# One hybrid layer: gated chunked recurrence, softmax attention and a gated MLP

A Trainium2 kernel in Tile, and a series of changes to it. Each change is traced through the code, then its result is given.

Python generators (dense projections, four recurrent heads, attention, MLP) are woven by `Weave`, whose time estimates decide only the order in which instructions are traced. Tensor-engine work is issued in that traced order through `stamp_issue_order_token`; the other engines and DMAs are ordered by data dependences on tiles, by slots, and by the `after` edges. SBUF and PSUM tiles come from tagged rings, such as the two-slot "t2" ring that `ot`, `rT`, `oT` and several others share. Fp32 operands of large products are split into `hi` and `lo` and multiplied in three terms. Intermediate results pass through DRAM tiles: `odram` carries head outputs, `ddram` carries reciprocal softmax sums, `ndram` carries the second norm, and `mixer` carries the attention output except that of the last group.

## The inputs

The reference program's inputs, by name, type and shape:

~~~text
x: float32 [1, 1024, 1024]
norm1_w: float32 [1, 1024]
w_in: float32 [1, 1024, 3592]
conv_qkv_w: float32 [1, 4, 1536]
a_log: float32 [1, 4]
dt_bias: float32 [1, 4]
gdn_norm_w: float32 [1, 128]
w_out: float32 [1, 1024, 1024]
norm2_w: float32 [1, 1024]
w_up: float32 [1, 1024, 5632]
ffn_conv_w: float32 [1, 3, 5632]
w_down: float32 [1, 2816, 1024]
final_norm_w: float32 [1024]
~~~

## The kernel

This version passes the check below. Parts that the changes do not touch are left out, as marked.

~~~python
import numpy as np
from contextlib import ExitStack
import concourse.bass as bass
import concourse.tile as tile
from concourse import mybir
F32 = mybir.dt.float32
F32R = mybir.dt.float32r
AF = mybir.ActivationFunctionType
OP = mybir.AluOpType
AX = mybir.AxisListType
PSUM = bass.MemoryType.PSUM
DRAM = bass.MemoryType.DRAM
P = 128
S = 1024
KT = 8
H = 4
NCH = 8
FT = 22
NEG = -1.0e30
APART = 0.5
KSLACK = 1.0
EPS = 1e-6
SLOTS = {"kT": 2, "kU": 2, "dv": 2, "dw": 2, "kt": 4, "uy": 5, "qa": 4, "ev": 2, "go": 2, "Xa": 7, "Xb": 9}
TURNS = {"kT*": ("kT", "kU"), "dv*": ("dv", "dw"), "X": ("Xa",) * 7 + ("Xb",) * 9}
HTAGS = ("kU", "kU", "dw", "dw", "kt", "kt", "kt", "kt", "uy", "uy", "uy", "uy", "uy", "qa", "qa", "qa", "qa",
# ... lines 26 to 28 left out
PTAGS = ("Xb",) * 9 + ("Xa",) * 2
TOKEN = "pe"
SLACK = 3.0
HOP = 0.5
ASLACK = 1.2
MSLACK = 1.5
PSLACK = 0.5
TSLACK = -1.0, -1.1
SSLACK = -1.0
URGENT = 400
VISITS = ((("a0",),), (("a1", "b0"),), (("a2", "b1"), ("c0",)), (("a3", "b2"), ("c1", "d0")),
          (("b3",), ("c2", "d1")), (("c3", "d2"),), (("d3",),))
VISITS = [[[(s[0], int(s[1])) for s in run] for run in visit] for visit in VISITS]
DENSE = ([("k", 3), ("V", 0), ("V", 1)] + [(c, h) for h in range(4) for c in "qv"]
         + [("a", p, i) for p in range(4) for i in range(2)] + [("z", h) for h in range(4)])
class Weave:
    def __init__(self):
        self.pe = 0.0
        self.free = {}
        self.ready = {}
        self.made = {}
        self.used = {}
        self.rings = {}
        self.streams = []
        self.done = set()
    def add(self, level, gen):
        self.streams.append([self.pe, level, len(self.streams), gen])
    def slot(self, tile, tag, bufs):
        ring = self.rings.setdefault(tag, [])
        name = tile.tensor.name
        self.ready[name] = self.used.get(ring[-bufs], 0.0) if len(ring) >= bufs else 0.0
        ring.append(name)
        return tile
    def slot_free(self, tag, bufs):
        ring = self.rings.get(tag, [])
        return self.used.get(ring[-bufs], 0.0) - self.pe if len(ring) >= bufs else 0.0
    def account(self, engine, us, outs, ins, lag):
        names = [a.tensor.name for a in outs + ins]
        free = max(self.free.get(engine, 0.0), self.pe)
        t = max([free] + [d.get(n, 0.0) for n in names for d in (self.ready, self.made)]) + us
        self.free[engine] = free + us
        for n in names:
            self.used[n] = max(self.used.get(n, 0.0), t + lag)
        for a in outs:
            self.ready[a.tensor.name] = t + lag
    def product(self, us, out, *ins):
        names = [a.tensor.name for a in ins] + [out.tensor.name]
        self.pe = max([self.pe] + [self.ready.get(n, 0.0) for n in names]) + us
        for n in names:
            self.used[n] = max(self.used.get(n, 0.0), self.pe + 0.25)
        self.made[out.tensor.name] = self.pe + 0.25
    def need(self, *tiles, slack=0.0):
        return max([0.0] + [self.ready.get(t.tensor.name, 0.0) for t in tiles]) - self.pe + slack
    def until(self, name):
        while name not in self.done:
            yield 0.3
# ... lines 85 to 101 left out
class Engine:
    def __init__(self, wv, eng, name, fixed, per, lag=0.28, first=None):
        self.args = wv, eng, name, fixed, per, lag, first
    def __getattr__(self, op):
        wv, eng, name, fixed, per, lag, first = self.args
        def call(*a, **kw):
            aps = [x for x in a + tuple(kw.values()) if hasattr(x, "tensor")]
            acc = [kw["accum_out"]] if "accum_out" in kw else []
            n = float(np.prod(aps[0].shape[1:]))
            us = 0.3 + 0.165 * n if kw.get("op") == OP.pow else fixed + per * n
            if "func" not in kw and acc and name == "scalar" and a[2] == AF.Square:
                us += 0.15
            wv.account(name, us, aps[:1] + acc, aps[1:], lag)
            if first is None:
                return getattr(eng, op)(*a, **kw)
            with first(offset=URGENT):
                return getattr(eng, op)(*a, **kw)
        return call
def hybrid_layer(tc, I, out):
    nc = tc.nc
    wv = Weave()
    ve = Engine(wv, nc.vector, "vector", 0.07, 0.00105)
    ac = Engine(wv, nc.scalar, "scalar", 0.12, 0.00085)
    uv = Engine(wv, nc.vector, "vector", 0.07, 0.00105, first=tc.high_priority)
    ua = Engine(wv, nc.scalar, "scalar", 0.12, 0.00085, first=tc.high_priority)
    po_ = Engine(wv, nc.gpsimd, "gpsimd", 0.15, 0.0021)
    sy = Engine(wv, nc.sync, "sync", 0.05, 0.00142, 2.2)
    sq = Engine(wv, nc.sync, "small", 0.05, 0.00036, 0.4)
    sa = Engine(wv, nc.scalar, "actq", 0.05, 0.00142, 2.2)
    es = ExitStack()
    cp = es.enter_context(tc.tile_pool(name="cp", bufs=1))
    wp = es.enter_context(tc.tile_pool(name="wp", bufs=1))
    lp = es.enter_context(tc.tile_pool(name="lp", bufs=1))
    sp = es.enter_context(tc.tile_pool(name="sp", bufs=1))
    pp_ = es.enter_context(tc.tile_pool(name="pp", bufs=2, space=PSUM))
    dp = es.enter_context(tc.tile_pool(name="dp", bufs=1, space=DRAM))
    def tile_(pool, shape, dt, name, tag, bufs):
        return wv.slot(pool.tile(list(shape), dt, name=name, tag=tag, bufs=bufs), tag, bufs)
    turns = {}
    def A(name, tag, dt=F32, shape=(P, 1024)):
        if tag in TURNS:
            i = turns[tag] = turns.get(tag, -1) + 1
            tag = TURNS[tag][i % len(TURNS[tag])]
        return tile_(lp, shape, dt, name, tag, SLOTS[tag])
    def X(name, dt=F32R):
        return A(name, "X", dt)
    def const(name, shape, src=None):
        t = cp.tile(list(shape), F32, name=name)
        if src is not None:
            sy.dma_start(t, src)
        return t
    order = mybir.DependencyInfo(mybir.DependencyClass.NoSync, mybir.DependencyReason.DATA)
    def after(inst, anchor, reason="keeps a slot free until it is needed"):
        tc.add_manual_dep(inst.ins, anchor.ins.name, order, reason=reason)
    def mm(dst, lhs, rhs, us, start=True, stop=True, **kw):
        tc.stamp_issue_order_token(nc.tensor.matmul(dst, lhs, rhs, start=start, stop=stop, **kw).ins, TOKEN)
        wv.product(us, dst, lhs, rhs)
    def tp(dst, src, idt=None, us=0.11):
        tc.stamp_issue_order_token(nc.tensor.transpose(dst, src, ident if idt is None else idt).ins, TOKEN)
        wv.product(us, dst, src)
    def mm3(dst, lhs, rhs, first, last, **kw):
        us = 0.2135 * rhs[0].shape[-1] / 512
        mm(dst, lhs[0], rhs[0], us, first, False, **kw)
        mm(dst, lhs[0], rhs[1], us, False, False, **kw)
        mm(dst, lhs[1], rhs[0], us, False, last, **kw)
    last = {}
    def split(src, hi, lo):
        last["whi"] = ac.activation(hi, src, AF.Copy)
        return ve.tensor_tensor(lo, src, hi.bitcast(F32), op=OP.subtract)
    def raw_weight(src, n=1024):
        st = tile_(wp, [P, n], F32, "wst", "wst", 2)
        sy.dma_start(st, src)
        return st
    def weight(src, n=1024, st=None, spare=False):
        if st is None:
            st = raw_weight(src, n)
# ... lines 178 to 185 left out
    def wk_by_halves(src):
        st = raw_weight(src)
        hi = tile_(wp, [P, 1024], F32R, "whi", "whi", 2)
        lo = tile_(wp, [P, 1024], F32R, "wlo", "wlo", 2)
        for h in range(2):
            sl = half(h)
            ua.activation(hi[:, sl], st[:, sl], AF.Copy)
            uv.tensor_tensor(lo[:, sl], st[:, sl], hi[:, sl].bitcast(F32), op=OP.subtract)
        return [t.rearrange("p (k m) -> p k m", k=KT) for t in (hi, lo)]
    def wk(src, st=None):
        return [t.rearrange("p (k m) -> p k m", k=KT) for t in weight(src, st=st)]
    n1 = const("n1", [P, KT])
    sa.dma_start(n1, I["n1"])
    mhalf = const("mhalf", [P, NCH])
    ve.memset(mhalf, -0.5)
    phalf = const("phalf", [P, NCH])
    ve.memset(phalf, 0.5)
    def rsqrt(dst, src, n):
        po_.tensor_tensor(dst, src, mhalf[:, :n], op=OP.pow)
    mixer = dp.tile([8, P, S], F32, name="mixer")
    mdram = dp.tile([H, 32, 1024], F32, name="mdram")
    gdram = dp.tile([NCH * H, P], F32, name="gdram")
    xdram = dp.tile([H, 32, 1024], F32, name="xdram")
    xtdram = dp.tile([H, 32, 1024], F32, name="xtdram")
    apark = dp.tile([4, 2, P, S], F32, name="apark")
    vpark = dp.tile([S, 512], F32, name="vpark")
    qpark = dp.tile([H, P, S], F32, name="qpark")
    atpark = dp.tile([H, P, S], F32, name="atpark")
    ddram = dp.tile([7, 8, P], F32, name="ddram")
    ndram = dp.tile([S], F32, name="ndram")
    odram = dp.tile([H, 32, 4 * S], F32, name="odram")
    xpark = dp.tile([KT, P, S], F32, name="xpark")
    upark = dp.tile([FT, P, S], F32, name="upark")
    def bank(tag, name="ps"):
        return tile_(pp_, (P, 512), F32, name, tag, 2)
    def next_bank(tag, *tiles, slack=0.0):
        while max(wv.need(*tiles), wv.slot_free(tag, 2)) + slack > 1e-3:
            yield max(wv.need(*tiles), wv.slot_free(tag, 2)) + slack
        return bank(tag)
    def half(i):
        return slice(i * 512, i * 512 + 512)
    def v8(t):
        return t.rearrange("p (c t) -> p c t", c=NCH)
    warm = tile_(sp, [P, P], F32, "warm", "r1", 1)
    ve.memset(warm, 1.0)
    xs, xts = [], []
    acc = A("acc", "go")
    wk0 = []
    def split_x(xt, k, sl):
        hi, lo = xs[k]
        inst = ua.activation(hi[:, sl], xt[:, sl], AF.Copy, scale=n1[:, k:k + 1])
        if k == 0:
            after(inst, his[0] if sl.start else whis[0], "in the order of arrival")
        if k == 1:
            after(inst, whis[1], "the weights come first")
        his[k:] = [inst]
        lo_of[0] = uv.scalar_tensor_tensor(lo[:, sl], xt[:, sl], n1[:, k:k + 1], hi[:, sl].bitcast(F32), op0=OP.mult,
                                           op1=OP.subtract)
    def split_first(src, hi, lo):
        whis.append(ua.activation(hi, src, AF.Copy))
        if len(whis) == 3:
            after(whis[2], his[1], "in the order of arrival")
        return uv.tensor_tensor(lo, src, hi.bitcast(F32), op=OP.subtract)
    his, los, lo_of, sqs, whis = [], [], [None], [], []
    def square(k, hi, lo):
        sq = A("sq", "qa")
        late = "the products wait for the splits first"
        after(ac.activation(sq, xts[k], AF.Square), hi, late)
        sqs.append(sq)
        if k == 1:
            after(ve.tensor_tensor(acc, sqs[0], sq, op=OP.add), lo, late)
        elif k > 1:
            after(ve.tensor_tensor(acc, acc, sq, op=OP.add), lo, late)
# ... lines 259 to 312 left out
    pst = [bank(t) for t in ("hf", "asc", "ch") for _ in range(2)]
    def first():
        for k in range(KT):
            w = wk0[k // 2]
# ... lines 317 to 357 left out
    beta = sp.tile([P, NCH, H], F32, name="beta")
    gc = sp.tile([P, NCH, H], F32, name="gc")
    ngam = sp.tile([P, NCH, H], F32, name="ngam")
    ngc = sp.tile([P, NCH, H], F32, name="ngc")
    def gates():
# ... lines 363 to 377 left out
        ba = sp.tile([P, NCH, 8], F32, name="ba")
# ... lines 379 to 383 left out
        zt = sp.tile([P, NCH, H], F32, name="zt")
        ve.tensor_tensor(zt, ba[:, :, H:], dtb[:, None, :].to_broadcast([P, NCH, H]), op=OP.add)
        az = sp.tile([P, NCH, H], F32, name="az")
# ... lines 387 to 390 left out
        ea = sp.tile([P, H], F32, name="ea")
        ac.activation(ea, alog, AF.Exp)
        g = sp.tile([P, NCH, H], F32, name="g")
# ... lines 394 to 406 left out
        wv.done.add("gates")
    def scaled(pair, name, by_class=False, tag="ev", t=None, hs=(0, 1)):
        if t is None:
            t = A(name, tag)
# ... lines 411 to 420 left out
    kends = {}
    def conv_silu(xr, j, name, tag):
        y = A(name, tag)
        ac.activation(y, xr, AF.Copy, scale=gcw[:, j, 3:4])
# ... lines 425 to 435 left out
        return y
    def silu2(xr, name):
        y = A(name, "ev")
        ac.activation(y, xr, AF.Tanh, scale=0.5)
        ve.scalar_tensor_tensor(y, y, 1.0, xr, op0=OP.add, op1=OP.mult)
        return y
    def small(name, bufs=2):
        return tile_(sp, (P, NCH), F32, name, name, bufs)
    G = [dict() for _ in range(H)]
    T = {}
    gated = {}
    def first_keys():
        xr = [scaled(pst[2 * h:2 * h + 2], "xr", tag=("ev", "ev", "qa")[h]) for h in range(3)]
        for h in range(3):
            T["k", h] = conv_silu(xr[h], 4 + h, "kT", "kT*")
            wv.add(3, kprep(h))
            yield wv.need(T["k", h])
    def dense():
# ... lines 454 to 467 left out
        def take():
            w = nxt.pop()
            i = place[0] = place[0] + 1
            if i < len(srcs):
                nxt.append(weight(None, st=raw.pop(), spare=i >= 17))
            if i + 1 < len(srcs):
                raw.append(raw_weight(srcs[i + 1]))
            return w
# ... lines 476 to 493 left out
        for i, col in enumerate(DENSE):
# ... lines 495 to 502 left out
            for hh in range(2):
                pt = bank("hf")
                yield wv.need(pt, *w)
                for k in range(KT):
                    mm3(pt, [t[:, k, :] for t in w], [t[:, half(hh)] for t in xs[k]], k == 0, k == KT - 1)
                    yield 0.0
                pair.append(pt)
                if hh == 0:
                    xr = A("aqkv" if kind == "a" else "xr", "go" if kind == "k" else "ev")
                scaled(pair, "xr", kind == "a", t=xr, hs=(hh,))
            if kind == "k":
                T["k", h] = conv_silu(xr, 4 + h, "kT", "kT*")
                wv.add(3, kprep(h))
            elif kind == "q":
                q = conv_silu(xr, h, "qT", "qa")
                wv.add(4, qprep(h, q))
            elif kind == "v":
                v = conv_silu(xr, 8 + h, "vT", "qa")
                wv.add(4, vprep(h, v))
            elif kind == "z":
                og = gated[h] = A("og", "kT*")
                of = odram[h].rearrange("j (c a t) -> a j c t", c=NCH, a=4)
                for a in range(4):
                    sq.dma_start(v8(og)[32 * a:32 * a + 32], of[a])
                ve.scalar_tensor_tensor(og, og, gw2, silu2(xr, "zz"), op0=OP.mult, op1=OP.mult)
            else:
                sy.dma_start(apark[h, col[2]], xr)
                wv.done.add(col)
        wv.done.add("dense")
    def tokens(src, dst, scale=None, ss=None):
        for hh in range(2):
            pt = yield from next_bank("atr", src)
            for c in range(4):
                i = 4 * hh + c
                tp(pt[:, c * P:(c + 1) * P], src[:, i * P:(i + 1) * P])
            if dst is not None and scale is None:
                ua.activation(dst[:, half(hh)], pt, AF.Copy)
            for c in range(4):
                i = 4 * hh + c
                if scale is not None:
                    ua.activation(dst[:, i * P:(i + 1) * P], pt[:, c * P:(c + 1) * P], AF.Copy,
                                         scale=scale[:, i:i + 1])
                if ss is not None:
                    sq = tile_(sp, [P, P], F32, "sq", ("osq", "w2", "w3", "r2", "r3", "w1", "r1", "w0")[i], 1)
                    ua.activation(sq, pt[:, c * P:(c + 1) * P], AF.Square, accum_out=ss[:, i:i + 1])
        return dst
    def kprep(h):
# ... lines 550 to 562 left out
        def decays():
            for c in range(NCH):
                inst = ac.activation(v8(dec)[:, c, :], v8(dec)[:, c, :], AF.Exp, bias=ngc[:, c, h:h + 1])
                after(inst, kends[h][0], late)
                if h:
                    after(inst, last["whi"], "products wait for the weights first")
        if h == 0:
            decays()
# ... lines 571 to 631 left out
    def vprep(h, vT):
        yield from wv.until(("q", h))
        yield wv.need(vT, slack=SLACK)
        G[h]["vtok"] = yield from tokens(vT, A("vtok", ("dv", "dw")[h % 2]), G[h]["nk"])
        wv.done.add(("v", h))
# ... lines 637 to 678 left out
        def v3(b, n):
            return b[:, :NCH * n].rearrange("p (c j) -> p c j", c=NCH)
        def step_a(h, c, o):
            for a, b in halves:
                mm(o[b, c, :], yts[h][a, c, b], x64[h][a, c, 0:32], 0.016)
        def step_b(h, c, o):
            for a, b in halves:
                mm(o[a, c, :], w1[h][b, c, :], yts[h][b, c, b], 0.016)
            b = halves[0][1]
            mm(o[b, c, :], yts[h][b, c, b], w1[h][b, c, :], 0.016)
        def step_c(h, c, o):
            mm(o[up, c, :], yts[h][lo, c, up], x64[h][lo, c, :], 0.076)
        def step_d(h, c, o):
            mm(o[lo, c, :], w2[h][up, c, :], yts[h][up, c, up], 0.076)
        def move_a(h, o):
            w = w1[h] = tile_(sp, [P, NCH, 32], F32, "w1", "t2", 2)
            ac.activation(w[halves[0][1]], o[halves[0][1]], AF.Copy)
            ve.tensor_copy(w[halves[1][1]], o[halves[1][1]])
        def move_b(h, o):
            for a, b in halves:
                ac.activation(yts[h][a, :, b], o[a], AF.Copy, scale=-1.0)
            ve.tensor_scalar(x64[h][32:64, :, 0:32], o[32:64], -1.0, None, op0=OP.mult)
        def move_c(h, o):
            w = w2[h] = tile_(sp, [P, NCH, 64], F32, "w2", "t2", 2)
            ac.activation(w[up], o[up], AF.Copy)
        def move_d(h, o):
            ve.tensor_scalar(yts[h][lo, :, up], o[lo], -1.0, None, op0=OP.mult)
            G[h]["yt"] = yts[h]
            wv.done.add(("m", h))
# ... lines 708 to 724 left out
    def chain_load(h, s):
        t = A("qat", "go" if s == 1 and h < 2 else "qa", shape=(P, 2, 512))
        sy.dma_start(t[:, 0, :], qpark[h][:, half(s)])
        sy.dma_start(t[:, 1, :], atpark[h][:, half(s)])
        return t
    ct = []
    def chain(h):
# ... lines 732 to 744 left out
        for c in range(NCH):
# ... lines 746 to 777 left out
            yield wv.need(w, qa, slack=HOP)
            po = yield from next_bank("atr")
            if c:
                mm(po[:, P:2 * P], qT, st, 0.215)
            mm(po[:, :P], at, w, 0.215)
            ua.activation(vtok[:, cs], po[:, :P], AF.Copy, scale=rq[:, c:c + 1])
            if c:
                uv.scalar_tensor_tensor(vtok[:, cs], po[:, P:2 * P], gq[:, c:c + 1], vtok[:, cs], op0=OP.mult,
                                        op1=OP.add)
            if c < NCH - 1:
                st = sn
            osq = tile_(sp, [P, P], F32, "osq", "osq", 1)
            ua.activation(osq, vtok[:, cs], AF.Square, accum_out=ms[:, c:c + 1])
            wv.done.add(("c", h, c))
        ve.tensor_scalar(ms, ms, 1.0 / 128, EPS, op0=OP.mult, op1=OP.add)
        rsqrt(ms, ms, NCH)
        po_.tensor_tensor(v8(vtok), v8(vtok), ms[:, :, None].to_broadcast([P, NCH, P]), op=OP.mult)
        wv.add(1, finish(h, vtok))
    def finish(h, osb):
        for i in (2, 3):
            yield from wv.until(("c", i, NCH - 1))
        yield wv.need(osb)
        for hh in range(2):
            yield 0.3
            ot = tile_(sp, [P, 512], F32, "ot", "t2", 2)
            for c in range(4):
                ve.transpose(ot[:, c * P:c * P + P], osb[:, (4 * hh + c) * P:(4 * hh + c + 1) * P])
            to = odram[h].rearrange("j (f b i) -> b j f i", f=32, b=4)[:, :, 16 * hh:16 * hh + 16]
            for b in range(4):
                sq.dma_start(to[b], ot[32 * b:32 * b + 32].rearrange("p (f i) -> p f i", i=32))
        wv.done.add(("o", h))
    def by_block(t):
        return t.rearrange("p (n c u) -> p n c u", n=NCH, c=4)
    def att_load(pi):
        qT, kT = [A(nm, "uy") for nm in ("qT", "kT")]
        for i, t in enumerate((qT, kT)):
            sy.dma_start(t, apark[pi, i])
        vn, vc = A("vn", "kt"), A("vc", "kt")
        cols = slice(pi * P, (pi + 1) * P)
        by_class = vpark.rearrange("(n u c) d -> c u n d", n=NCH, c=4)
        for c in range(4):
            sy.dma_start(v8(vn)[32 * c:32 * c + 32], by_class[c][:, :, cols])
        rows = vpark.rearrange("(b p c) d -> b p c d", b=2, c=4)
        for b in range(2):
            sy.dma_start(vc.rearrange("p (b c d) -> p b c d", b=2, c=4)[:, b], rows[b][:, :, cols])
        return qT, kT, vn, vc
    HALVES = (slice(0, 64), slice(64, 128))
    def attention():
# ... lines 826 to 838 left out
        def scores(pair, slack):
            for it, tag in zip(pair, ("asc", "atr")):
                n = it["n"]
                it["k0"] = max(n - 1, 0) * P
                it["near"] = (n + 1) * P - it["k0"]
                it["far"] = max(n - 1, 0) * 32
                it["wd"] = it["far"] + it["near"]
                it["ps"] = [bank(tag) for _ in range(2)]
            yield wv.need(*pair[0]["ps"], slack=slack)
            yield wv.need(pair[0]["q"], pair[0]["k"])
            for it in pair:
                n, k0, far, wd = it["n"], it["k0"], it["far"], it["wd"]
                for e, er in enumerate(HALVES):
                    mm(it["ps"][e][:, far:wd], it["q"][er, n * P:(n + 1) * P], it["k"][er, k0:k0 + wd - far],
                       0.00085 * (wd - far))
            for it in pair:
                n, far = it["n"], it["far"]
                for c in range(4 if far else 0):
                    o = slice(32 * c, 32 * c + 32)
                    for e, er in enumerate(HALVES):
                        mm(it["ps"][e][o, :far].rearrange("p (n u) -> p n u", u=32),
                           it["q"][er, n * P + 32 * c:n * P + 32 * c + 32], by_block(it["k"])[er, :far // 32, c, :],
                           0.00022 * far, tile_position=(64 * e, 32 * c))
                softmax(it)
        def softmax(it):
            pss, wd = it.pop("ps"), it["wd"]
            sm = it["sm"] = A("sm", "dv*", shape=(P, 2, 512))
            mx = tile_(sp, [P, 4], F32, "mx", "mx", 4)
            mn, den = mx[:, :2], mx[:, 2:]
            for e in range(2):
                uv.tensor_tensor_reduce(out=sm[:, e, :wd], in0=pss[e][:, :wd], in1=mk[:, 448 - wd:], scale=-0.125,
                                        scalar=-NEG, op0=OP.add, op1=OP.min, accum_out=mn[:, e:e + 1])
            for e in range(2):
                ua.activation(sm[:, e, :wd], sm[:, e, :wd], AF.Exp, bias=mn[:, e:e + 1], scale=-1.0,
                              accum_out=den[:, e:e + 1])
            it["den"] = den
        def ready_to_turn(pair):
            return max(wv.need(it["sm"], slack=t) for it, t in zip(pair, TSLACK))
        def turn(pair):
            pts = A("pt", "dv*", shape=(P, 2, 2, 256))
            for b, (it, tag) in enumerate(zip(pair, ("asc", "atr"))):
                sm, near, far, u, den = it["sm"], it["near"], it["far"], it["u"], it["den"]
                nn, nf = near // P, -(-far // P)
                pt = it["pt"] = pts[:, b]
                pps = [bank(tag) for _ in range(2)]
                pvs = [pp.rearrange("p (e i t) -> p e i t", e=2, t=64) for pp in pps]
                for e in range(2):
                    for i in range(nn + nf):
                        o = far + i * P if i < nn else (i - nn) * P
                        for pv, rr in zip(pvs, HALVES):
                            tp(pv[:, e, i, :], sm[rr, e, o:o + P], ident[rr, rr], 0.055)
                copies = uv.tensor_copy, lambda dst, src: ua.activation(dst, src, AF.Copy)
                for pv, rr, copy in zip(pvs, HALVES, copies):
                    copy(pt.rearrange("p e (i t) -> p e i t", t=P)[:, :, :nn, rr], pv[:, :, :nn, :])
                    for i in range(nf):
                        rows = min(it["far"] - i * P, P)
                        copy(it["pb"][i][:rows, :, u, rr], pv[:rows, :, nn + i, :])
                g = it["g"]
                if g["n"] < 7:
                    uv.reciprocal(dns[g["n"] % 2][:, 2 * u:2 * u + 2], den)
                    continue
                rd = it["rd"] = tile_(sp, [P, P], F32, "rd", ("r0", "r1", "w0", "w1")[u], 1)
                uv.reciprocal(den, den)
                po_.tensor_copy(rd.rearrange("p (e d) -> p e d", e=2), den[:, :, None].to_broadcast([P, 2, 64]))
        def rows_out(pair):
            g = pair[0]["g"]
            if g["n"] < 7 and pair[1]["u"] == 3:
                dt = tile_(sp, [P, 32], F32, "dt", "dt", 2)
                ve.transpose(dt, dns[g["n"] % 2])
                to = ddram[g["n"]]
                for b in range(4):
                    sq.dma_start(to[:, 32 * b:32 * b + 32], dt[32 * b:32 * b + 8, :])
                rT = g["rT"] = tile_(sp, [P, 512], F32, "rT", "t2", 2)
                for e, er in enumerate(HALVES):
                    src = to.rearrange("(u e) t -> e u t", e=2)[e]
                    sq.dma_start(rT[er].rearrange("p (u t) -> p u t", u=4),
                                 bass.AP(tensor=src.tensor, offset=src.offset, ap=[[0, 64]] + list(src.ap)))
        def spread(pair):
            g = pair[0]["g"]
            if g["n"] < 7:
                return
            yield wv.need(g["rb"], *[it["rd"] for it in pair])
            for it in pair:
                tp(g["rb"][:, it["u"] * P:(it["u"] + 1) * P], it["rd"])
            if pair[1]["u"] == 3:
                g["rT"] = tile_(sp, [P, 512], F32, "rT", "t2", 2)
                ac.activation(g["rT"], g["rb"], AF.Copy)
        def values(pair):
            po = pair[0]["g"]["po"]
            yield wv.need(po, pair[0]["pt"], slack=-PSLACK)
            for it in pair:
                u = it["u"]
                for i in range(it["near"] // P):
                    for e, er in enumerate(HALVES):
                        mm(po[er, u * P:(u + 1) * P], v8(it["vn"])[:, it["k0"] // P + i, er],
                           it["pt"][:, e, i * P:(i + 1) * P], 0.11, u == 0 and i == 0, False, skip_group_check=True)
        def merge_classes(g):
            vcv = g["vc"].rearrange("p (b c d) -> p b c d", b=2, c=4)
            po, hh = g["po"], g["hh"]
            yield wv.need(*g["pb"], slack=-PSLACK)
            parts = (((0, 128, 0), (1, 64, 2)) if hh else ((0, 64, 2),))
            for b, rows, u in parts:
                for c in range(4):
                    for e, er in enumerate(HALVES):
                        mm(po[er].rearrange("p (u t) -> p u t", u=4)[:, u:, 32 * c:32 * c + 32],
                           vcv[:rows, b, c, er], g["pb"][b][:rows, e, u:, 32 * c:32 * c + 32], 0.11 - 0.028 * u,
                           False, c == 3 and b == hh, skip_group_check=True)
        def give(g):
            po, hh = g["po"], g["hh"]
            oT = tile_(sp, [P, 512], F32, "oT", "t2", 2)
            by = [t.rearrange("p (n c u) -> p n c u", n=4, c=4) for t in (po, g["rT"])]
            ve.tensor_tensor(oT.rearrange("p (n u c) -> p n c u", n=4, c=4), *by, op=OP.mult)
            if g["pi"] < 3 or hh == 0:
                sy.dma_start(mixer[4 + g["pi"]][:, half(hh)], oT)
            else:
                last["oT"] = oT
            if hh == 1:
                wv.done.add(("o", 4 + g["pi"]))
        pipe = [None, None]
        ungiven = []
        def advance(pair):
            older, newer = pipe
            if newer is not None:
                yield ready_to_turn(newer)
            if older is not None:
                g = older[0]["g"]
                if older[0]["u"] == 0:
                    g.update(po=bank("ch"))
                    if g["n"] == 7:
                        g.update(rb=bank("ch"))
                yield from spread(older)
            if newer is not None:
                turn(newer)
            while ungiven:
                give(ungiven.pop())
            if newer is not None:
                rows_out(newer)
            if older is not None:
                yield from values(older)
                if older[1]["u"] == 3:
                    yield from merge_classes(g)
                    if g["n"] < 6:
                        ungiven.append(g)
                    else:
                        give(g)
            if pair is not None:
                yield from scores(pair, 0.3 if older is None else SSLACK)
            pipe[:] = newer, pair
        for pi in range(4):
            q, k, vn, vc = cur
            for hh in range(2):
                if hh == 1 and pi < 3:
                    yield from wv.until(("a", pi + 1, 1))
                    cur = att_load(pi + 1)
                pb = [A("pb", "qa", shape=(P, 2, 4, P)) for _ in range(1 + hh)]
                if pi == 3 and hh == 1:
                    wv.done.add("last group")
                for rows, b in (((slice(96, 128), 0), (slice(32, 64), 1)) if hh else ((slice(32, 64), 0),)):
                    po_.memset(pb[b][rows, :, 0 if b < hh else 2, :], 0.0)
                g = dict(pb=pb, hh=hh, pi=pi, vc=vc, n=2 * pi + hh)
                for u in (0, 2):
                    yield from advance([dict(n=4 * hh + i, u=i, q=q, k=k, vn=vn, pb=pb, g=g)
                                        for i in (u, u + 1)])
        for _ in range(2):
# ... lines 1003 to 1006 left out
    MORDER = (0, 4, 1, 5, 2, 6, 3, 7)
    def load_residual(m):
        x1[m] = A("x1", "kT")
        sy.dma_start(x1[m], I["xT"][m * P:(m + 1) * P, :])
# ... lines 1011 to 1074 left out
    B = {n: [None] * 4 for n in ("B11", "B21", "B22", "T1", "T2", "T3", "T4")}
    hcount = [0]
    def block(name, tag):
        t = A(name, tag, F32R, (P, 2, 512))
        return t[:, 0, :], t[:, 1, :]
    def hblock(name, i):
        b = B[name][i] = block(name, HTAGS[hcount[0]])
        hcount[0] += 1
        return b
    def split_block(b, src):
        return [ac.activation(b[0], src, AF.Copy),
                ve.tensor_tensor(b[1], src, b[0].bitcast(F32), op=OP.subtract)]
    def residual(m):
# ... lines 1088 to 1107 left out
        for h in range(2):
            sl = half(h)
            sq = tile_(sp, [P, 512], F32, "sq2", "t2", 2)
            ac.activation(rstdB[:, sl] if m == 0 else sq, x1[m][:, sl], AF.Square)
            if m:
                ve.tensor_tensor(rstdB[:, sl], rstdB[:, sl], sq, op=OP.add)
    def rms2_power():
        ps = bank("atr")
        for c in range(NCH):
            mm(ps[:, c:c + 1], rstdB[:, c * P:(c + 1) * P], ones[:, :1], 0.215)
        rs = tile_(sp, [P, 32], F32, "rs", "dt", 2)
        ve.memset(rs, 1.0)
        uv.tensor_scalar(rs[:, :NCH], ps[:, :NCH], 1.0 / 1024, EPS, op0=OP.mult, op1=OP.add)
        rsqrt(rs[:, :NCH], rs[:, :NCH], NCH)
        dt = tile_(sp, [P, 32], F32, "dt", "dt", 2)
        uv.transpose(dt, rs)
        to = ndram.rearrange("(c t) -> c t", c=NCH)
        for b in range(4):
            sq.dma_start(to[:, 32 * b:32 * b + 32], dt[32 * b:32 * b + NCH, :])
        sy.dma_start(rstdB, bass.AP(tensor=ndram.tensor, offset=ndram.offset, ap=[[0, P]] + list(ndram.ap)))
    W = {}
    raws = {}
    def load_up(n):
        raws[n] = []
        for gu in range(2):
            t = tile_(wp, [P, 1024], F32, "wst", "wst" if gu == 0 or n == 0 else "whi", 2)
            sy.dma_start(t, I["wu"][n, gu])
            raws[n].append(t)
    def up_weights(n, names):
        g, u = raws[n]
# ... lines 1138 to 1140 left out
        def combine(dst, a, b, op):
            made.append(ve.tensor_tensor(dst, a, b, op=op))
        if "A11" in names:
            if n == 0:
                for name, tag in (("A11", "whi"), ("S1", "wlo")):
                    t = tile_(wp, (P, 2, 512), F32R, name, tag, 2)
                    w[name] = (t[:, 0, :], t[:, 1, :])
# ... lines 1148 to 1170 left out
    def up_first():
        load_up(0)
        up_weights(0, ("A11", "S1"))
    PRODUCTS = {"P1": ("A11", "B11"), "P2": ("A12", "B21"), "P3": ("S4", "B22"), "P4": ("A22", "T4"),
                "P5": ("S1", "T1"), "P6": ("S2", "T2"), "P7": ("S3", "T3")}
    def up_product(n, name, pt, first=True, last=True, ks=range(4)):
        wn, hn = PRODUCTS[name]
        w = W[n][wn]
        for k in ks:
            yield wv.need(pt, w[0], w[1], *B[hn][k][:2])
            mm3(pt, [t[:, k * P:(k + 1) * P] for t in w[:2]], B[hn][k][:2], first and k == 0, last and k == 3,
                skip_group_check=True)
    def up(n, before):
        xg, xu = A("xg", "kT"), A("xu", "kT")
        pa = bank("asc", "pa")
        yield from up_product(n, "P1", pa, True, False)
        p1 = tile_(sp, [P, 512], F32, "p1", "t2", 2)
        ac.activation(p1, pa, AF.Copy)
        if before is not None:
            yield from before()
        pc = bank("ch", "pc")
        if before is None:
            yield from up_product(n, "P5", pc, True, False)
            pd = bank("hf", "pd")
            yield from up_product(n, "P2", pd, ks=range(3))
        yield from up_product(n, "P6", pa, False, False)
        u2 = tile_(wp, [P, 512], F32, "u2", "wlo", 2)
        last["u2"] = ac.activation(u2, pa, AF.Copy)
        if before is None:
            rms2_power()
        else:
            yield from up_product(n, "P5", pc, True, False)
        yield from up_product(n, "P7", pa, False, False)
        if before is None:
            yield from up_product(n, "P2", pd, False, ks=(3,))
        else:
            pd = yield from next_bank("hf")
            yield from up_product(n, "P2", pd)
        u3 = tile_(sp, [P, 512], F32, "u3", "t2", 2)
        last["u3"] = ac.activation(u3, pa, AF.Copy)
        ve.tensor_tensor(xu[:, half(1)], u3, pc, op=OP.add)
        ve.tensor_tensor(xg[:, half(0)], p1, pd, op=OP.add)
        yield from up_product(n, "P4", pa, False, True)
        ac.activation(xu[:, half(0)], pa, AF.Copy)
        def rest():
            yield from up_product(n, "P3", pc, False)
            ve.tensor_tensor(xg[:, half(1)], u2, pc, op=OP.add)
            del W[n]
            up_tail(n, xg, xu)
        ve.tensor_tensor(xu, xu, rstdB, op=OP.mult)
        last["rest"] = rest
    def up_tail(n, xg, xu):
        ys = []
        for gu, xr in ((1, xu), (0, xg)):
            j = gu * FT + n
            if gu == 0:
# ... lines 1227 to 1237 left out
    UORDER = ("A11", "S1", "S2", "S3", "A12", "S4", "A22")
# ... lines 1239 to 1253 left out
    HT = FT // 2
# ... lines 1255 to 1258 left out
    LAST = 5
    wcount = [0]
    def wd_tile(name="wd"):
        wcount[0] += 1
        return tile_(wp, [P, 2, 512], F32, name, ("wst", "whi", "wlo")[wcount[0] % 3], 2)
    def raw_tile(src):
        t = wd_tile()
        sy.dma_start(t, src)
        return t
    def wd_rows(j, mg):
        v = I["wd"].rearrange("(e j p) c -> j p e c", e=2, p=P)
        return v[j, :, :, mg * 512:mg * 512 + 512]
    def acts(name, tag, j, hh):
        t = A(name, tag, shape=(P, 2, 512))
        sy.dma_start(t, upark.rearrange("(e j) p t -> j p e t", e=2)[j, :, :, half(hh)])
        return t
    def split_pair(src):
        hi, lo = [], []
        for d in (hi, lo):
            d.append(A("pr", PTAGS[pcount[0] % len(PTAGS)], F32R, (P, 2, 512)))
            pcount[0] += 1
        made = split_block((hi[0], lo[0]), src)
        highs.append(made[0])
        lows.append(made[1])
        return [(hi[0][:, i, :], lo[0][:, i, :]) for i in range(2)]
    def split_one(src, tag=None):
        if tag is None:
            tag = PTAGS[pcount[0] % len(PTAGS)]
            pcount[0] += 1
        t = A("pr", tag, F32R, (P, 2, 512))
        b = t[:, 0, :], t[:, 1, :]
        lows.append(split_block(b, src)[1])
        return b
    highs, lows, added = [], [], []
    def behind(inst, n):
        after(inst, added[n], "the banks of the stage are added first")
    def prep(stage, j):
# ... lines 1296 to 1340 left out
    def load_x1(mg, hh):
        for m in range(4 * mg, 4 * mg + 4):
            if not hh:
                x1h[m] = A("x1h", ("kT", "kT", "dv", "dv", "Xa", "Xa", "Xa", "Xa")[m])
            sy.dma_start(x1h[m][:, half(hh)], xpark[m][:, half(hh)])
    def down(pd, i, op, sl, first, last_):
        (whi, wlo), (hhi, hlo) = op
        c = slice(i * P, (i + 1) * P)
        mm3(pd[:, sl], (whi[:, c], wlo[:, c]), (hhi[:, sl], hlo[:, sl]), first, last_, skip_group_check=True)
    def part(m, hh, sl):
        return slice(512 * hh + sl.start, 512 * hh + sl.stop)
    def add_to(pd, m, hh, sl):
        x = x1h[m][:, part(m, hh, sl)]
        added.append(ve.tensor_tensor(x, x, pd[:, sl], op=OP.add))
        return added[-1]
    def complete(m, hh, sl, apart=False):
        sp_ = part(m, hh, sl)
        x = x1h[m][:, sp_]
# ... lines 1359 to 1364 left out
    def mean_of(hh, sl, tag, more=None):
# ... lines 1366 to 1375 left out
        return rs
    def turned(rs, sl, tag):
        pb = bank(tag)
        for c in range((sl.stop - sl.start) // P):
            tp(pb[:, c * P:(c + 1) * P], rs[:, c:c + 1].to_broadcast([P, P]))
        return pb
    def scale_out(hh, sl, pb, ms=range(8), queues=(sy,), anchor=None):
        for m in ms:
            x = x1h[m][:, part(m, hh, sl)]
            inst = ve.scalar_tensor_tensor(x, x, fw[:, m:m + 1], pb[:, :sl.stop - sl.start], op0=OP.mult, op1=OP.mult)
            if anchor is not None:
                after(inst, anchor, "the sums of the last banks go first")
            queues[m % len(queues)].dma_start(out[m * P:(m + 1) * P, part(m, hh, sl)], x)
    def final_norm(hh, sl, tags, between=None):
        rs = mean_of(hh, sl, tags[0])
        if between is not None:
            between()
        scale_out(hh, sl, turned(rs, sl, tags[1]))
    STEPS = [(s_, j) for s_ in range(4) for j in range(HT)]
    XLOADS = {6: (0, 0), 12: (1, 0), 14: (0, 1), 16: (1, 1)}
    ADDS = (((0, 0), (0, 0)), ((0, 1), (1, 1)), ((1, 1), (0, 1)))
# ... lines 1397 to 1425 left out
        def last_product(i, sl):
            for j in range(HT - LAST, HT):
                down(pa[i], i, ops[3, j][0], sl, False, j == HT - 1)
            total = add_to(pa[i], 4 + i, 0, sl)
            return total, complete(4 + i, 0, sl, sl.start > 0 and i == 3)
# ... lines 1431 to 1461 left out
    def tile_of(c):
        return w[:, c:c + 128].reshape(8, 128, 128).transpose(1, 0, 2).reshape(128, 1024)
# ... lines 1464 to 1496 left out
def kernel(**inputs):
# ... lines 1498 to 1501 left out
    I = {n: nc.dram_tensor(f"in_{n}", a.shape, mybir.dt.from_np(a.dtype), kind="ExternalInput").ap()
         for n, a in arrays.items()}
    out = nc.dram_tensor("out_xT", (1024, S), F32, kind="ExternalOutput").ap()
# ... lines 1505 to 1509 left out
~~~

## The check

Each version is built for the chip and then run in the instruction-level simulator with its race detector on. The run must end, and the outputs must be finite and agree with the reference within bounds. A version can fail by a data race (a PSUM bank conflict among them), a semaphore race, a deadlock, NaN or inf, wrong values, a read of memory that it has not written, or a refusal by the build. The simulator fills memory that was never written with NaN and refuses most reads of bytes that still belong to an earlier tile. Tile gives a tile its slot at its first write; tiles of one tag take their slots in the order in which the code first writes them, while other ready work may be reordered; a deadlock over slots is found when the kernel is built.

## Change 1, to the kernel above

~~~diff
--- before.py
+++ after.py
@@ -900,7 +900,6 @@
                 rd = it["rd"] = tile_(sp, [P, P], F32, "rd", ("r0", "r1", "w0", "w1")[u], 1)
                 uv.reciprocal(den, den)
                 po_.tensor_copy(rd.rearrange("p (e d) -> p e d", e=2), den[:, :, None].to_broadcast([P, 2, 64]))
-        def rows_out(pair):
             g = pair[0]["g"]
             if g["n"] < 7 and pair[1]["u"] == 3:
                 dt = tile_(sp, [P, 32], F32, "dt", "dt", 2)
@@ -971,8 +970,6 @@
                 turn(newer)
             while ungiven:
                 give(ungiven.pop())
-            if newer is not None:
-                rows_out(newer)
             if older is not None:
                 yield from values(older)
                 if older[1]["u"] == 3:
~~~

The body of `rows_out` is moved to the end of `turn`, so `dt`, the `ddram` round trip and `rT` are now issued before any pending `give`. Two things are to be checked: whether `give` can obtain a "t2" slot for `oT` in the new order of `rT` and `oT`, and whether every reciprocal into `dns` precedes the transpose into `dt`.

`rT` and `oT` both come from tag "t2", which has 2 slots, and tiles of one tag are first written in code order. `turn` on the second pair of group 0 now writes the `rT` of group 0. The next `advance` runs `merge_classes` and, because `g["n"] < 6`, only does `ungiven.append(g)`. In the `advance` after that, `turn(newer)` handles the second pair of group 1 and writes a second `rT`; only then does `give(ungiven.pop())` ask for the `oT` of group 0.

Both slots now hold an `rT`. The first is freed by the multiply in `give` that reads it, and that multiply writes `oT`, which has no slot. The second is freed by the `give` of group 1, whose `oT` stands later in the ring. Neither can move.

The reciprocals are in order. The moved block stands after the `for` loop, so `continue` ends only one item, and columns 0 to 7 of `dns` are written before `ve.transpose(dt, ...)`. The circle at `oT` remains, and slot allocation cannot finish.

Verdict: it deadlocks.

Result: the version deadlocked.

~~~text
DeadlockException: Deadlock detected!
Tile x1_5252 (needed by I-5253, InstDMACopy from kernel.py::116) is waiting for a slot of tag 'kT' of pool 'lp' (bufs=2); all of that tag's slots are held by og_4758, og_5181.
Tile whi_4082 (needed by I-4084, InstActivation from kernel.py::116) is waiting for a slot of tag 'whi' (without tag= or offset=, a tile's tag is its name) of pool 'wp' (bufs=2); all of that tag's slots are held by whi_3309, whi_3644.
Tile oT_3724 (needed by I-3725, InstTensorTensor from kernel.py::116) is waiting for a slot of tag 't2' of pool 'sp' (bufs=2); all of that tag's slots are held by rT_3489, rT_3721.
[cut]
~~~

## Change 2, to the kernel above

~~~diff
--- before.py
+++ after.py
@@ -794,17 +794,14 @@
         po_.tensor_tensor(v8(vtok), v8(vtok), ms[:, :, None].to_broadcast([P, NCH, P]), op=OP.mult)
         wv.add(1, finish(h, vtok))
     def finish(h, osb):
-        for i in (2, 3):
-            yield from wv.until(("c", i, NCH - 1))
-        yield wv.need(osb)
         for hh in range(2):
-            yield 0.3
+            pt = yield from next_bank("atr", osb)
+            for c in range(4):
+                i = 4 * hh + c
+                tp(pt[:, c * P:(c + 1) * P], osb[:, i * P:(i + 1) * P])
             ot = tile_(sp, [P, 512], F32, "ot", "t2", 2)
-            for c in range(4):
-                ve.transpose(ot[:, c * P:c * P + P], osb[:, (4 * hh + c) * P:(4 * hh + c + 1) * P])
-            to = odram[h].rearrange("j (f b i) -> b j f i", f=32, b=4)[:, :, 16 * hh:16 * hh + 16]
-            for b in range(4):
-                sq.dma_start(to[b], ot[32 * b:32 * b + 32].rearrange("p (f i) -> p f i", i=32))
+            ac.activation(ot, pt, AF.Copy, scale=gw2)
+            sy.dma_start(mixer[h][:, half(hh)], ot)
         wv.done.add(("o", h))
     def by_block(t):
         return t.rearrange("p (n c u) -> p n c u", n=NCH, c=4)
@@ -900,7 +897,6 @@
                 rd = it["rd"] = tile_(sp, [P, P], F32, "rd", ("r0", "r1", "w0", "w1")[u], 1)
                 uv.reciprocal(den, den)
                 po_.tensor_copy(rd.rearrange("p (e d) -> p e d", e=2), den[:, :, None].to_broadcast([P, 2, 64]))
-        def rows_out(pair):
             g = pair[0]["g"]
             if g["n"] < 7 and pair[1]["u"] == 3:
                 dt = tile_(sp, [P, 32], F32, "dt", "dt", 2)
@@ -955,7 +951,6 @@
             if hh == 1:
                 wv.done.add(("o", 4 + g["pi"]))
         pipe = [None, None]
-        ungiven = []
         def advance(pair):
             older, newer = pipe
             if newer is not None:
@@ -969,18 +964,11 @@
                 yield from spread(older)
             if newer is not None:
                 turn(newer)
-            while ungiven:
-                give(ungiven.pop())
-            if newer is not None:
-                rows_out(newer)
             if older is not None:
                 yield from values(older)
                 if older[1]["u"] == 3:
                     yield from merge_classes(g)
-                    if g["n"] < 6:
-                        ungiven.append(g)
-                    else:
-                        give(g)
+                    give(g)
             if pair is not None:
                 yield from scores(pair, 0.3 if older is None else SSLACK)
             pipe[:] = newer, pair
~~~

`finish` now transposes on the tensor engine, scales by `gw2` and writes `mixer[h]`, `rows_out` joins `turn`, and `give` follows `merge_classes` directly. Two things are to be checked: whether the DRAM tile that the "z" column loads into `og` is the one `finish` writes, and whether `ot`, `rT` and `oT` can each obtain a "t2" slot in the new order.

The "z" column takes `of` from `odram[h]` and loads `og` by `sq.dma_start(v8(og)[32 * a:32 * a + 32], of[a])`: four quarters of 32 partitions by 8 chunks by 128 tokens. The diff leaves these lines alone. In `finish` it removes the view `to` of `odram[h]` and the eight stores through it, and the two stores now written go to `mixer[h][:, half(hh)]`. The load has lost its producer, waits for no store, and reads memory that still holds the NaN fill.

`gw2` also stands twice now, in `ac.activation(ot, pt, AF.Copy, scale=gw2)` and in the "z" multiply. That stays hidden, because the scaled copy in `mixer[h]` is not what `og` loads.

On "t2", `turn` writes the `rT` of a group, and `give(g)` writes its `oT` after `merge_classes`, before a later `turn` asks for the next `rT`. One `rT` is open at a time, and each `ot` is released by its own store, so two slots suffice. The build completes, and the first quarter load of `og` brings in NaN.

Verdict: it produces NaN or inf.

Result: the version produced NaN or inf.

~~~text
NonfiniteError: odram_89 has 32768 nan elements, 100%
~~~

## Change 3, to the kernel above

~~~diff
--- before.py
+++ after.py
@@ -233,7 +233,12 @@
     wk0 = []
     def split_x(xt, k, sl):
         hi, lo = xs[k]
-        inst = ua.activation(hi[:, sl], xt[:, sl], AF.Copy, scale=n1[:, k:k + 1])
+        if k == 0:
+            mid = sl.start + 256
+            ve.tensor_scalar(hi[:, mid:sl.stop], xt[:, mid:sl.stop], n1[:, k:k + 1], None, op0=OP.mult)
+            inst = ua.activation(hi[:, sl.start:mid], xt[:, sl.start:mid], AF.Copy, scale=n1[:, k:k + 1])
+        else:
+            inst = ua.activation(hi[:, sl], xt[:, sl], AF.Copy, scale=n1[:, k:k + 1])
         if k == 0:
             after(inst, his[0] if sl.start else whis[0], "in the order of arrival")
         if k == 1:
@@ -521,10 +526,8 @@
                 wv.add(4, vprep(h, v))
             elif kind == "z":
                 og = gated[h] = A("og", "kT*")
-                of = odram[h].rearrange("j (c a t) -> a j c t", c=NCH, a=4)
-                for a in range(4):
-                    sq.dma_start(v8(og)[32 * a:32 * a + 32], of[a])
-                ve.scalar_tensor_tensor(og, og, gw2, silu2(xr, "zz"), op0=OP.mult, op1=OP.mult)
+                sy.dma_start(og, mixer[h])
+                ve.tensor_tensor(og, og, silu2(xr, "zz"), op=OP.mult)
             else:
                 sy.dma_start(apark[h, col[2]], xr)
                 wv.done.add(col)
~~~

For `k == 0`, `split_x` divides the making of `hi` between vector and scalar engines, and the "z" column loads `og` from `mixer[h]`, multiplying without `gw2`. Two things are to be checked: whether both parts of `hi` are complete before `lo` and the products read them, and whether `mixer[h]` holds the `gw2`-scaled output of `finish` when `og` is loaded.

For `k == 0`, `mid` is `sl.start + 256`. The vector engine writes `hi[:, mid:sl.stop]` and the scalar engine writes `hi[:, sl.start:mid]`, so the parts meet at `mid` and cover `sl`. `lo` reads `hi[:, sl]` whole and therefore depends on both writers, as does each product reading a half of `xs[0]`. `lo` subtracts the `hi` actually stored, so the split is consistent whichever engine rounded it. This place holds.

The "z" column now issues `sy.dma_start(og, mixer[h])`, a [128, 1024] load for h from 0 to 3. `finish` is untouched: its view is `to = odram[h]...`, and its eight stores per head land there. `give` stores to `mixer[4 + g["pi"]]`, which is index 4 and above. The output of `finish` thus sits in `odram[h]`, while `og` loads a `mixer[h]` that still holds the fill for unwritten memory, NaN in every element.

A second fault follows: "z" no longer multiplies by `gw2`, and `finish` does not apply it either. The load comes before that multiply, so the NaN is met first.

Verdict: it produces NaN or inf.

Result: the version produced NaN or inf.

~~~text
NonfiniteError: mixer_78 has 131072 nan elements, 100%
~~~

## Change 4, to the kernel above

~~~diff
--- before.py
+++ after.py
@@ -794,11 +794,8 @@
         po_.tensor_tensor(v8(vtok), v8(vtok), ms[:, :, None].to_broadcast([P, NCH, P]), op=OP.mult)
         wv.add(1, finish(h, vtok))
     def finish(h, osb):
-        for i in (2, 3):
-            yield from wv.until(("c", i, NCH - 1))
         yield wv.need(osb)
         for hh in range(2):
-            yield 0.3
             ot = tile_(sp, [P, 512], F32, "ot", "t2", 2)
             for c in range(4):
                 ve.transpose(ot[:, c * P:c * P + P], osb[:, (4 * hh + c) * P:(4 * hh + c + 1) * P])
@@ -900,18 +897,17 @@
                 rd = it["rd"] = tile_(sp, [P, P], F32, "rd", ("r0", "r1", "w0", "w1")[u], 1)
                 uv.reciprocal(den, den)
                 po_.tensor_copy(rd.rearrange("p (e d) -> p e d", e=2), den[:, :, None].to_broadcast([P, 2, 64]))
-        def rows_out(pair):
             g = pair[0]["g"]
             if g["n"] < 7 and pair[1]["u"] == 3:
                 dt = tile_(sp, [P, 32], F32, "dt", "dt", 2)
                 ve.transpose(dt, dns[g["n"] % 2])
                 to = ddram[g["n"]]
                 for b in range(4):
-                    sq.dma_start(to[:, 32 * b:32 * b + 32], dt[32 * b:32 * b + 8, :])
+                    sy.dma_start(to[:, 32 * b:32 * b + 32], dt[32 * b:32 * b + 8, :])
                 rT = g["rT"] = tile_(sp, [P, 512], F32, "rT", "t2", 2)
                 for e, er in enumerate(HALVES):
                     src = to.rearrange("(u e) t -> e u t", e=2)[e]
-                    sq.dma_start(rT[er].rearrange("p (u t) -> p u t", u=4),
+                    sy.dma_start(rT[er].rearrange("p (u t) -> p u t", u=4),
                                  bass.AP(tensor=src.tensor, offset=src.offset, ap=[[0, 64]] + list(src.ap)))
         def spread(pair):
             g = pair[0]["g"]
@@ -955,7 +951,6 @@
             if hh == 1:
                 wv.done.add(("o", 4 + g["pi"]))
         pipe = [None, None]
-        ungiven = []
         def advance(pair):
             older, newer = pipe
             if newer is not None:
@@ -969,18 +964,11 @@
                 yield from spread(older)
             if newer is not None:
                 turn(newer)
-            while ungiven:
-                give(ungiven.pop())
-            if newer is not None:
-                rows_out(newer)
             if older is not None:
                 yield from values(older)
                 if older[1]["u"] == 3:
                     yield from merge_classes(g)
-                    if g["n"] < 6:
-                        ungiven.append(g)
-                    else:
-                        give(g)
+                    give(g)
             if pair is not None:
                 yield from scores(pair, 0.3 if older is None else SSLACK)
             pipe[:] = newer, pair
~~~

`finish` loses its waits on the chains, the body of `rows_out` moves into `turn` with its DMAs issued through `sy`, and `give` directly follows `merge_classes`. Two things are to be checked: whether `ot`, `rT` and `oT` can each obtain a "t2" slot in the order now written, and whether the loads of `rT` from `ddram` follow the stores from `dt`.

Tag "t2" has 2 slots. For a group below 7, `turn` on its second pair writes `rT`; the next `advance` runs `values`, `merge_classes` and `give(g)`, which writes `oT` while reading `rT`; the `advance` after that asks for the next `rT`. For group 7, `spread` writes `rT` and `give` follows in the same `advance`. The order is `rT`, `oT`, `rT`, `oT`, with one `rT` open at a time.

An `ot` is written from `osb` and released by its four stores into `odram`. Attention waits for `("o", h)` of all four heads, so no `ot` falls between an `rT` and its `oT`. No `ot` waits for `give`, so `oT` gets its slot. The diff leaves the other users of the ring alone, and for groups below 6 it brings each `oT` one `advance` nearer to its `rT`. The dropped yields only steered tracing; the transposes still depend on `osb`.

Four stores of [8, 32] fill `ddram[g["n"]]`, and the two loads read its even and its odd rows, 128 columns each, so each overlaps all four stores. `sy` and `sq` both wrap `nc.sync`. The Trainium skill ("DMA: Bandwidth & Descriptors") says a shared queue does not order dependent DMAs and a completion semaphore does; the read-after-write dependence generates that wait.

Verdict: it passes the check.

Result: the version passed the check.

## Change 5, to the kernel above

~~~diff
--- before.py
+++ after.py
@@ -521,10 +521,17 @@
                 wv.add(4, vprep(h, v))
             elif kind == "z":
                 og = gated[h] = A("og", "kT*")
-                of = odram[h].rearrange("j (c a t) -> a j c t", c=NCH, a=4)
-                for a in range(4):
-                    sq.dma_start(v8(og)[32 * a:32 * a + 32], of[a])
-                ve.scalar_tensor_tensor(og, og, gw2, silu2(xr, "zz"), op0=OP.mult, op1=OP.mult)
+                if h > 1:
+                    of = odram[h].rearrange("j (c a t) -> a j c t", c=NCH, a=4)
+                    for a in range(4):
+                        sq.dma_start(v8(og)[32 * a:32 * a + 32], of[a])
+                else:
+                    sy.dma_start(og, mixer[h])
+                zz = silu2(xr, "zz")
+                if h > 1:
+                    ve.scalar_tensor_tensor(og, og, gw2, zz, op0=OP.mult, op1=OP.mult)
+                else:
+                    ve.tensor_tensor(og, og, zz, op=OP.mult)
             else:
                 sy.dma_start(apark[h, col[2]], xr)
                 wv.done.add(col)
@@ -794,17 +801,23 @@
         po_.tensor_tensor(v8(vtok), v8(vtok), ms[:, :, None].to_broadcast([P, NCH, P]), op=OP.mult)
         wv.add(1, finish(h, vtok))
     def finish(h, osb):
-        for i in (2, 3):
-            yield from wv.until(("c", i, NCH - 1))
-        yield wv.need(osb)
-        for hh in range(2):
-            yield 0.3
+        if h > 1:
+            yield wv.need(osb)
+            for hh in range(2):
+                ot = tile_(sp, [P, 512], F32, "ot", "t2", 2)
+                for c in range(4):
+                    ve.transpose(ot[:, c * P:c * P + P], osb[:, (4 * hh + c) * P:(4 * hh + c + 1) * P])
+                to = odram[h].rearrange("j (f b i) -> b j f i", f=32, b=4)[:, :, 16 * hh:16 * hh + 16]
+                for b in range(4):
+                    sq.dma_start(to[b], ot[32 * b:32 * b + 32].rearrange("p (f i) -> p f i", i=32))
+        for hh in range(2 * (h < 2)):
+            pt = yield from next_bank("atr", osb)
+            for c in range(4):
+                i = 4 * hh + c
+                tp(pt[:, c * P:(c + 1) * P], osb[:, i * P:(i + 1) * P])
             ot = tile_(sp, [P, 512], F32, "ot", "t2", 2)
-            for c in range(4):
-                ve.transpose(ot[:, c * P:c * P + P], osb[:, (4 * hh + c) * P:(4 * hh + c + 1) * P])
-            to = odram[h].rearrange("j (f b i) -> b j f i", f=32, b=4)[:, :, 16 * hh:16 * hh + 16]
-            for b in range(4):
-                sq.dma_start(to[b], ot[32 * b:32 * b + 32].rearrange("p (f i) -> p f i", i=32))
+            ac.activation(ot, pt, AF.Copy, scale=gw2)
+            sy.dma_start(mixer[h][:, half(hh)], ot)
         wv.done.add(("o", h))
     def by_block(t):
         return t.rearrange("p (n c u) -> p n c u", n=NCH, c=4)
~~~

Heads 0 and 1 now go through tensor-engine transposes and `mixer`, heads 2 and 3 keep `odram`, and `finish` no longer waits for the chains. Two things are to be checked: whether each head's `og` is loaded from the tile `finish` wrote and scaled once by `gw2`, and whether `ot`, `rT` and `oT` can each obtain a "t2" slot.

For h of 0 or 1, `range(2 * (h < 2))` runs twice. Each pass transposes four [128, 128] blocks of `osb` into `pt`, so partitions become channels, and `ac.activation(ot, pt, AF.Copy, scale=gw2)` applies the per-channel weight. The two stores fill both halves of `mixer[h]`. "z" loads that tile and uses `ve.tensor_tensor`, without `gw2`. For h of 2 or 3 the loop has zero trips: the unscaled output goes to `odram[h]`, "z" loads from there, and `scalar_tensor_tensor` applies `gw2`. Each head is scaled once, and `("o", h)` is added after the last store on both paths.

On "t2", with 2 slots, `give` of the previous group still precedes `rows_out`, so the order is `oT`, then the next `rT`. While that `rT` waits, an `oT` in the other slot is released by its `mixer` store, and an `ot` by its own stores; the other users of the ring are not edited. These stores depend on work traced earlier, not on the pending `give`. An `ot` therefore returns its slot, and the following `oT` finds it free.

Verdict: it passes the check.

Result: the version passed the check.

## Change 6, on top of change 4

~~~diff
--- before.py
+++ after.py
@@ -126,7 +126,6 @@
     ua = Engine(wv, nc.scalar, "scalar", 0.12, 0.00085, first=tc.high_priority)
     po_ = Engine(wv, nc.gpsimd, "gpsimd", 0.15, 0.0021)
     sy = Engine(wv, nc.sync, "sync", 0.05, 0.00142, 2.2)
-    sq = Engine(wv, nc.sync, "small", 0.05, 0.00036, 0.4)
     sa = Engine(wv, nc.scalar, "actq", 0.05, 0.00142, 2.2)
     es = ExitStack()
     cp = es.enter_context(tc.tile_pool(name="cp", bufs=1))
@@ -212,8 +211,6 @@
     qpark = dp.tile([H, P, S], F32, name="qpark")
     atpark = dp.tile([H, P, S], F32, name="atpark")
     ddram = dp.tile([7, 8, P], F32, name="ddram")
-    ndram = dp.tile([S], F32, name="ndram")
-    odram = dp.tile([H, 32, 4 * S], F32, name="odram")
     xpark = dp.tile([KT, P, S], F32, name="xpark")
     upark = dp.tile([FT, P, S], F32, name="upark")
     def bank(tag, name="ps"):
@@ -233,7 +230,12 @@
     wk0 = []
     def split_x(xt, k, sl):
         hi, lo = xs[k]
-        inst = ua.activation(hi[:, sl], xt[:, sl], AF.Copy, scale=n1[:, k:k + 1])
+        if k == 0:
+            mid = sl.start + 256
+            ve.tensor_scalar(hi[:, mid:sl.stop], xt[:, mid:sl.stop], n1[:, k:k + 1], None, op0=OP.mult)
+            inst = ua.activation(hi[:, sl.start:mid], xt[:, sl.start:mid], AF.Copy, scale=n1[:, k:k + 1])
+        else:
+            inst = ua.activation(hi[:, sl], xt[:, sl], AF.Copy, scale=n1[:, k:k + 1])
         if k == 0:
             after(inst, his[0] if sl.start else whis[0], "in the order of arrival")
         if k == 1:
@@ -521,10 +523,8 @@
                 wv.add(4, vprep(h, v))
             elif kind == "z":
                 og = gated[h] = A("og", "kT*")
-                of = odram[h].rearrange("j (c a t) -> a j c t", c=NCH, a=4)
-                for a in range(4):
-                    sq.dma_start(v8(og)[32 * a:32 * a + 32], of[a])
-                ve.scalar_tensor_tensor(og, og, gw2, silu2(xr, "zz"), op0=OP.mult, op1=OP.mult)
+                sy.dma_start(og, mixer[h])
+                ve.tensor_tensor(og, og, silu2(xr, "zz"), op=OP.mult)
             else:
                 sy.dma_start(apark[h, col[2]], xr)
                 wv.done.add(col)
@@ -794,14 +794,14 @@
         po_.tensor_tensor(v8(vtok), v8(vtok), ms[:, :, None].to_broadcast([P, NCH, P]), op=OP.mult)
         wv.add(1, finish(h, vtok))
     def finish(h, osb):
-        yield wv.need(osb)
         for hh in range(2):
+            pt = yield from next_bank("atr", osb)
+            for c in range(4):
+                i = 4 * hh + c
+                tp(pt[:, c * P:(c + 1) * P], osb[:, i * P:(i + 1) * P])
             ot = tile_(sp, [P, 512], F32, "ot", "t2", 2)
-            for c in range(4):
-                ve.transpose(ot[:, c * P:c * P + P], osb[:, (4 * hh + c) * P:(4 * hh + c + 1) * P])
-            to = odram[h].rearrange("j (f b i) -> b j f i", f=32, b=4)[:, :, 16 * hh:16 * hh + 16]
-            for b in range(4):
-                sq.dma_start(to[b], ot[32 * b:32 * b + 32].rearrange("p (f i) -> p f i", i=32))
+            ac.activation(ot, pt, AF.Copy, scale=gw2)
+            sy.dma_start(mixer[h][:, half(hh)], ot)
         wv.done.add(("o", h))
     def by_block(t):
         return t.rearrange("p (n c u) -> p n c u", n=NCH, c=4)
@@ -1103,16 +1103,16 @@
         ps = bank("atr")
         for c in range(NCH):
             mm(ps[:, c:c + 1], rstdB[:, c * P:(c + 1) * P], ones[:, :1], 0.215)
-        rs = tile_(sp, [P, 32], F32, "rs", "dt", 2)
-        ve.memset(rs, 1.0)
-        uv.tensor_scalar(rs[:, :NCH], ps[:, :NCH], 1.0 / 1024, EPS, op0=OP.mult, op1=OP.add)
-        rsqrt(rs[:, :NCH], rs[:, :NCH], NCH)
-        dt = tile_(sp, [P, 32], F32, "dt", "dt", 2)
-        uv.transpose(dt, rs)
-        to = ndram.rearrange("(c t) -> c t", c=NCH)
-        for b in range(4):
-            sq.dma_start(to[:, 32 * b:32 * b + 32], dt[32 * b:32 * b + NCH, :])
-        sy.dma_start(rstdB, bass.AP(tensor=ndram.tensor, offset=ndram.offset, ap=[[0, P]] + list(ndram.ap)))
+        rs = sp.tile([P, NCH], F32, name="rs")
+        uv.tensor_scalar(rs, ps[:, :NCH], 1.0 / 1024, EPS, op0=OP.mult, op1=OP.add)
+        rsqrt(rs, rs, NCH)
+        return rs
+    def rms2_spread(rs):
+        for h in range(2):
+            pb = bank("atr")
+            for c in range(4):
+                tp(pb[:, c * P:(c + 1) * P], rs[:, 4 * h + c:4 * h + c + 1].to_broadcast([P, P]))
+            ve.tensor_copy(rstdB[:, half(h)], pb)
     W = {}
     raws = {}
     def load_up(n):
@@ -1185,12 +1185,13 @@
         u2 = tile_(wp, [P, 512], F32, "u2", "wlo", 2)
         last["u2"] = ac.activation(u2, pa, AF.Copy)
         if before is None:
-            rms2_power()
+            yield from up_product(n, "P2", pd, False, ks=(3,))
+            rs = rms2_power()
         else:
             yield from up_product(n, "P5", pc, True, False)
         yield from up_product(n, "P7", pa, False, False)
         if before is None:
-            yield from up_product(n, "P2", pd, False, ks=(3,))
+            rms2_spread(rs)
         else:
             pd = yield from next_bank("hf")
             yield from up_product(n, "P2", pd)
~~~

`odram`, `ndram` and `sq` are removed: `finish` passes through `mixer`, `rms2_spread` broadcasts `rs` by transposes, and `split_x` shares `hi` between two engines for `k == 0`. Two things are to be checked: whether `rstdB` is read by `rms2_power`, overwritten by `rms2_spread` and only then multiplied into `xu`, and whether `mixer[h]` is written with `gw2` applied before `og` loads it.

`residual` accumulates squares in `rstdB`. `rms2_power` reads all 8 blocks of `rstdB` in matmuls against `ones` and leaves `rs`, [128, 8], with token t of chunk c at `rs[t, c]`. `rms2_spread(rs)` is called after "P7": for each half, four transposes of `rs[:, 4 * h + c:4 * h + c + 1]` broadcast to [128, 128] put that column's tokens along every row of `pb`, and `ve.tensor_copy` overwrites 512 columns of `rstdB`. The copies depend on `rs`, hence on the 8 matmuls, so the old contents are read first. `ve.tensor_tensor(xu, xu, rstdB, op=OP.mult)` is traced later and depends on both copies. "P2" keeps its order too: k of 0 to 2, then 3 with `first` false.

`finish` transposes each half of `osb`, applies `scale=gw2` once, and stores 512 columns into `mixer[h]`; two stores fill the 1024 that `og` loads, and "z" multiplies only by `silu2`. `("o", h)` follows both stores.

For `k == 0` the two writers of `hi` meet at `mid`, and `lo` reads the whole of `hi[:, sl]`, so it waits for both.

Verdict: it passes the check.

Result: the version passed the check.

## Change 7, on top of change 4

~~~diff
--- before.py
+++ after.py
@@ -903,11 +903,11 @@
                 ve.transpose(dt, dns[g["n"] % 2])
                 to = ddram[g["n"]]
                 for b in range(4):
-                    sy.dma_start(to[:, 32 * b:32 * b + 32], dt[32 * b:32 * b + 8, :])
+                    sq.dma_start(to[:, 32 * b:32 * b + 32], dt[32 * b:32 * b + 8, :])
                 rT = g["rT"] = tile_(sp, [P, 512], F32, "rT", "t2", 2)
                 for e, er in enumerate(HALVES):
                     src = to.rearrange("(u e) t -> e u t", e=2)[e]
-                    sy.dma_start(rT[er].rearrange("p (u t) -> p u t", u=4),
+                    sq.dma_start(rT[er].rearrange("p (u t) -> p u t", u=4),
                                  bass.AP(tensor=src.tensor, offset=src.offset, ap=[[0, 64]] + list(src.ap)))
         def spread(pair):
             g = pair[0]["g"]
@@ -1103,16 +1103,16 @@
         ps = bank("atr")
         for c in range(NCH):
             mm(ps[:, c:c + 1], rstdB[:, c * P:(c + 1) * P], ones[:, :1], 0.215)
-        rs = tile_(sp, [P, 32], F32, "rs", "dt", 2)
-        ve.memset(rs, 1.0)
-        uv.tensor_scalar(rs[:, :NCH], ps[:, :NCH], 1.0 / 1024, EPS, op0=OP.mult, op1=OP.add)
-        rsqrt(rs[:, :NCH], rs[:, :NCH], NCH)
-        dt = tile_(sp, [P, 32], F32, "dt", "dt", 2)
-        uv.transpose(dt, rs)
-        to = ndram.rearrange("(c t) -> c t", c=NCH)
-        for b in range(4):
-            sq.dma_start(to[:, 32 * b:32 * b + 32], dt[32 * b:32 * b + NCH, :])
-        sy.dma_start(rstdB, bass.AP(tensor=ndram.tensor, offset=ndram.offset, ap=[[0, P]] + list(ndram.ap)))
+        rs = sp.tile([P, NCH], F32, name="rs")
+        uv.tensor_scalar(rs, ps[:, :NCH], 1.0 / 1024, EPS, op0=OP.mult, op1=OP.add)
+        rsqrt(rs, rs, NCH)
+        return rs
+    def rms2_spread(rs):
+        for h in range(2):
+            pb = bank("atr")
+            for c in range(4):
+                tp(pb[:, c * P:(c + 1) * P], rs[:, 4 * h + c:4 * h + c + 1].to_broadcast([P, P]))
+            ve.tensor_copy(rstdB[:, half(h)], pb)
     W = {}
     raws = {}
     def load_up(n):
~~~

The `ddram` and `rT` DMAs are issued through `sq`, and `rms2_power` now returns `rs`, with the broadcast into `rstdB` placed in a new function `rms2_spread`. Two things are to be checked: whether the loads of `rT` follow the stores into `ddram`, and whether `rstdB` holds the reciprocal root from `rs` when `up` multiplies it into `xu`.

`sq` and `sy` are both `Engine` wrappers of `nc.sync`; they differ in the name and the time constants given to `Weave`. Four stores from `dt` cover the [8, 128] block `ddram[g["n"]]`, and the two `rT` loads read its even and its odd rows, 128 columns each, so each keeps a read-after-write dependence on all four stores. The first place holds.

`residual` leaves in `rstdB` the per-partition sums of squares over the eight `x1` tiles, not yet summed over partitions. `rms2_power` reads them in 8 matmuls and makes the reciprocal root in `rs`. The DMA from `ndram` that overwrote `rstdB` is deleted, and the copy replacing it sits in `rms2_spread`. In `up` the call is the bare statement `rms2_power()`, so the returned `rs` is dropped, and the diff adds a definition of `rms2_spread` without a call in `up`.

At `ve.tensor_tensor(xu, xu, rstdB, op=OP.mult)` the tile still holds raw sums of squares. `xu` is multiplied by a finite quantity that varies by partition instead of the normalising root. No wait or slot is missing, so the run ends with wrong numbers.

Verdict: it gives wrong values.

Result: the version gave wrong values.

~~~text
output 0 (1, 1024, 1024): relative error 8.107e-01 (under 2e-2 is asked for); farthest at (0, 477, 591): 21.992385864257812 for -14.200661659240723
~~~
